# A change to a kernel

A Trainium2 kernel in raw Bass. Each change is traced through the code before it is run; then its result is given, and at the end why.

## The inputs

From the reference program:

~~~python
D_MODEL = 1024
BATCH = 1
SEQ = 1024
DEPTH = 1
D_MIX = D_MODEL
D_SGU = D_MIX // 2
SGU_GROUPS = 4
SGU_GROUP_DIM = D_SGU // SGU_GROUPS
CHUNK = 128
N_HEADS = 8
HEAD_DIM = (D_MIX - D_SGU) // N_HEADS
N_KV_HEADS = 2
GQA_GROUP = N_HEADS // N_KV_HEADS
ROT_DIM = HEAD_DIM // 4
ROPE_THETA = 500000.0
IDX_HEADS = 8
IDX_DIM = 64
TOPK_MAX = 256
Q_BLOCK = 128
D_FF = 4 * D_MODEL
EPS = 1e-6
COL_SIZES = (D_SGU, D_SGU,
             N_HEADS * HEAD_DIM,
             N_KV_HEADS * HEAD_DIM,
             N_KV_HEADS * HEAD_DIM,
             IDX_HEADS * IDX_DIM,
             IDX_DIM,
             IDX_HEADS)
D_IN = sum(COL_SIZES)
_first_inputs = first_inputs
_narrow_inputs = first_inputs
RWKV_WIDTH = D_MODEL // 2
RWKV_HEAD = 64
RWKV_HEADS = RWKV_WIDTH // RWKV_HEAD
DECAY_LORA = 64
AAA_LORA = 64
GATE_LORA = 128
LNX_EPS = 64e-5
DECAY_SCALE = math.exp(-0.5)
SSM_WIDTH = D_MODEL // 2
SSM_GROUP = 16
SSM_GROUPS = SSM_WIDTH // SSM_GROUP
SSM_STATE = 64
def setup_inputs(seed=0):
    out = dict(first_inputs(seed))
    for name, value in second_inputs(seed + 1).items():
        if name != "x":
            out[name + "_2"] = value
    return out
def setup_inputs(seed=0):
    import zlib
    import numpy as np
    out = dict(_drawn_inputs(seed))
    spreads = {}
    factors = {}
    for name, (base, spread) in spreads.items():
        noise = np.random.default_rng([zlib.crc32(name.encode()), seed]).standard_normal(out[name].shape)
        drawn = base * np.exp(spread * noise) if base else spread * noise
        out[name] = __import__('jax').numpy.asarray(drawn.astype(out[name].dtype))
    for name, factor in factors.items():
        out[name] = (out[name] * factor).astype(out[name].dtype)
    return out
~~~

## The kernel

This version passes the check below. Parts that the changes do not touch are left out, as marked.

~~~python
from contextlib import ExitStack
import numpy as np
import concourse.bass as bass
from concourse import mybir
P = 128
S = 1024
D = 1024
HALF = 512
KT = D // P
NT = S // P
D_SGU = 512
HEADS = 8
# ... lines 13 to 17 left out
WT = W2 // P
CH = 64
SHIFT_TILES = 14
GATE_TILES = 16
SSM_TILES = 16
RING = 4
# ... lines 24 to 37 left out
COLS = [
# ... lines 39 to 44 left out
COL_AT = {}
_n = 0
for _name, _k in COLS:
    COL_AT[_name] = (_n, _k)
# ... lines 49 to 59 left out
class Signal:
    def __init__(self, nc, ctx, name):
        self.sem = nc.alloc_semaphore(name) if ctx is None else ctx.enter_context(nc.semaphore(name))
# ... lines 63 to 66 left out
    def __init__(self, of, base, every=1):
        self.sem, self.of, self.base, self.every = of.sem, of, base, every
    def at(self, count):
        return self.of.n + self.base + self.every * count
class Core:
    def __init__(self, nc, ctx, dram):
        self.nc, self.ctx, self.dram = nc, ctx, dram
        self.names, self.shared, self.passing = {}, {}, None
        self.ring_order, self.ring_turn = [], 0
        self.psum = ctx.enter_context(nc.psum_tensor("psum", [P, 8, HALF], F32))
        self.ring = self.sbuf(ctx, "weight_ring", [P, RING, KT * P])
        self.cols = self.sbuf(ctx, "cols", [P, N_COLS])
# ... lines 79 to 81 left out
        self.setup = self.flag("setup_loaded")
        self.slab_loaded = [self.flag(f"slab_loaded_{i}") for i in range(RING)]
        self.slab_used = self.flag("slab_used")
        self.slab_high = self.flag("slab_high")
        self.slab_split = self.flag("slab_split")
        self.tile_high = self.flag("tile_high")
        self.tile_split = self.flag("tile_split")
        self.part_free = self.flag("part_free")
        self.acc_free = self.flag("acc_free")
        self.posted = self.flag("posted")
# ... lines 92 to 102 left out
        self.load_done = self.flag("load_done")
        self.store_done = self.flag("store_done")
    def sbuf(self, ctx, name, shape, dt=F32):
        n = self.names[name] = self.names.get(name, 0) + 1
        return ctx.enter_context(self.nc.sbuf_tensor(name if n == 1 else f"{name}_{n}", shape, dt))
    def turn_of_ring(self):
        turn, self.ring_turn = self.ring_turn, self.ring_turn + 1
        return 0 < turn < len(self.ring_order), (self.ring_order + [None])[min(turn + 1, len(self.ring_order))]
# ... lines 111 to 114 left out
    def pair(self, ctx, name, shape):
        return [self.sbuf(ctx, name + part, shape, F32R)[:] for part in ("_high", "_low")]
    def shared_flag(self, name):
        if name not in self.shared:
            self.shared[name] = Signal(self.nc, self.ctx, name)
        return self.shared[name]
    def flag(self, name):
        if self.passing is None:
            return Signal(self.nc, self.ctx, name)
        self.passing.append(Signal(self.nc, None, name))
        return self.passing[-1]
    def stay_busy(self, pe, bank, times):
        for _ in range(times):
            pe.matmul(self.psum[:, bank, 0:P], self.const("ident"), self.const("ident"), start=True, stop=True)
# ... lines 129 to 132 left out
    def col(self, name, t=0, n=1):
        at = COL_AT[name][0] + t
        return self.cols[:, at:at + n]
    def const(self, name):
        at, n = CONST_AT[name]
        return self.consts[:, at:at + n]
class Chain:
    def __init__(self, eng, of):
        self.eng, self.of, self.n = eng, of, of.n
    def step(self, ins):
        ins.then_inc(self.of.sem, 1)
        self.n += 1
        return self.n
    def wait(self, n=None):
        self.eng.wait_ge(self.of.sem, self.n if n is None else n)
    def __call__(self, ins):
        self.step(ins)
        self.wait()
def load_setup(nc, K):
    with nc.Block() as block:
        @block.sync
        def _(sp):
            sp.dma_start(K.cols[:], K.dram["cols"]).then_inc(K.setup.sem, 16)
            sp.dma_start(K.consts[:], K.dram["consts"]).then_inc(K.setup.sem, 16)
            sp.wait_ge(K.setup.sem, 32)
        @block.tensor
        def _(pe):
            pe.sem_inc(K.slab_used.sem, RING)
        @block.scalar
        def _(act):
            act.sem_inc(K.acc_free.sem, 2)
            act.sem_inc(K.posted.sem, 2)
    K.setup.n = 32
def split(dve, chain, x, high, low):
    sem, value = chain
    dve.tensor_copy(high, x).then_inc(sem, 1)
    dve.wait_ge(sem, value)
    return dve.tensor_tensor(out=low, in0=x, in1=high.bitcast(F32), op=ALU.subtract)
def round_tile(act, K, k, x, high):
    act.activation(high[:, k, :], x[:, k, :], ACT.Copy).then_inc(K.tile_high.sem, 1)
def rest_of_tile(dve, K, high0, k, x, high, low):
# ... lines 174 to 182 stand in the diff
    weights, cols = after
    for last in range(total - RING, total):
# ... lines 185 to 335 stand in the diff
    with ExitStack() as ctx:
        sq = K.sbuf(ctx, "squares", [P, 2, S])
        odd = K.sbuf(ctx, "odd_squares", [P, S])
        root = K.sbuf(ctx, "root", [P, S])
        pairs = tiles // 2
        odd0, pair0 = K.odd_ready.n, K.pair_summed.n
        sq0, used0, root0, scale0, scaled0 = (K.sq_ready.n, K.sq_used.n, K.root_ready.n,
                                              K.scale_ready.n, K.scaled.n)
        with nc.Block() as block:
            if side or store is not None:
                @block.sync
                def _(sp):
                    if side:
                        sp.dma_start(side[0], side[1]).then_inc(K.load_done.sem, 16)
                        K.load_done.n += 16
                        sp.wait_ge(K.load_done.sem, K.load_done.n)
                    if store is not None:
                        for t in range(tiles):
                            sp.wait_ge(K.scaled.sem, scaled0 + t + 1)
                            sp.dma_start(store[:, t, :], out[:, t, :]).then_inc(K.store_done.sem, 16)
                        K.store_done.n += 16 * tiles
                        sp.wait_ge(K.store_done.sem, K.store_done.n)
            @block.scalar
            def _(act):
                for p in range(pairs):
                    if p >= 2:
                        act.wait_ge(K.sq_used.sem, used0 + p - 1)
                    act.activation(sq[:, p % 2, :], src[:, 2 * p, :], ACT.Square).then_inc(K.sq_ready.sem, 1)
                act.wait_ge(K.sq_used.sem, used0 + pairs)
                act.activation(root[:], K.psum[:, 4:6, :], ACT.Ln, scale=1.0 / size, bias=K.col(eps)) \
# ... lines 366 to 368 left out
                if bias is not None:
                    for t in range(tiles):
                        act.wait_ge(K.scaled.sem, scaled0 + t + 1)
                        ins = act.activation(out[:, t, :], out[:, t, :], ACT.Identity, bias=bias(t))
                        ins.then_inc(K.act_done.sem, 1)
            @block.tensor
            def _(pe):
                for p in range(pairs):
                    pe.wait_ge(K.pair_summed.sem, pair0 + p + 1)
                    for h in range(2):
                        mm = pe.matmul(K.psum[:, 4 + h, :], K.const("ones"),
                                       sq[:, p % 2, h * HALF:(h + 1) * HALF],
                                       start=(p == 0), stop=(p == pairs - 1))
                    mm.then_inc(K.sq_used.sem, 1)
# ... lines 383 to 403 left out
                def _(pool):
                    for t in range(1, tiles, 2):
                        pool.wait_ge(K.scaled.sem, scaled0 + t + 1)
                        pool.tensor_tensor(out=out[:, t, :], in0=src[:, t, :], in1=add[:, t, :], op=ALU.add)
# ... lines 408 to 418 left out
        def _(sp):
            for to, of in pairs:
                sp.dma_start(to, of).then_inc(K.load_done.sem, 16)
                K.load_done.n += 16
            sp.wait_ge(K.load_done.sem, K.load_done.n)
# ... lines 424 to 440 left out
def opening(nc, K, x, of, cos, sin, room, w_val):
    LATER = 2 * KT
    psum = K.psum
    with ExitStack() as ctx:
# ... lines 445 to 448 left out
        landed = [K.shared_flag(f"landed_{n}") for n in range(4)]
        landed0 = [f.n for f in landed]
        row_kept, w_val_landed = K.shared_flag("mod_row_kept"), K.shared_flag("w_val_landed")
        used0, loaded0, load0 = K.slab_used.n, [f.n for f in K.slab_loaded], K.load_done.n
        sq0, sq_used0, root0, dve0, act0, pe0 = (f.n for f in (K.sq_ready, K.sq_used, K.root_ready, K.dve_done,
                                                               K.act_done, K.pe_done))
        _, after = K.turn_of_ring()
        at = {}
        with nc.Block() as block:
            @block.sync
            def _(sp):
                sp.dma_start(pos_i[:], K.dram["positions"].broadcast_to([P, S])).then_inc(K.load_done.sem, 16)
                for half in range(2):
                    tiles = slice(4 * half, 4 * half + 4)
                    sp.dma_start(x[:, tiles, :], of[:, tiles, :]).then_inc(landed[half].sem, 16)
                for s in range(LATER):
                    sp.wait_ge(K.slab_used.sem, used0 + s + 1)
                    sp.dma_start(K.ring[:, s % RING, :], K.dram["w_ada"][s]).then_inc(K.slab_loaded[s % RING].sem, 16)
                sp.dma_start(w_val, K.dram["w_val"]).then_inc(w_val_landed.sem, 16)
                prefetch(sp, K, after, used0, LATER)
            @block.tensor
            def _(pe):
# ... lines 471 to 477 left out
                pe.wait_ge(K.slab_used.sem, used0 + RING + KT)
                for k in range(KT):
                    s = KT + k
                    pe.wait_ge(K.slab_loaded[s % RING].sem, loaded0[s % RING] + 16 * (s // RING + 1))
# ... lines 482 to 498 left out
            def _(dve):
# ... lines 500 to 509 left out
                for k in range(KT):
# ... lines 511 to 514 left out
                    else:
                        dve.wait_ge(K.slab_used.sem, used0 + RING + k)
                        ins = dve.scalar_tensor_tensor(out=part, in0=w, scalar=silu_c[:, k:k + 1], in1=part,
# ... lines 518 to 535 left out
            def _(act):
# ... lines 537 to 550 left out
                act.activation(root, psum[:, 4:6, :].rearrange("p b f -> p (b f)"), ACT.Ln, scale=1.0 / D,
                               bias=K.col("eps")).then_inc(K.root_ready.sem, 1)
# ... lines 553 to 560 left out
        for f, many in ((landed[0], 16), (landed[1], 16), (K.load_done, 16), (K.slab_used, LATER), (K.sq_ready, KT),
                        (K.sq_used, KT), (K.pe_done, 2), (K.act_done, 3), (K.root_ready, 2), (row_kept, 1),
                        (w_val_landed, 16)):
# ... lines 564 to 566 left out
def rotated_product(nc, K, x, parts, rot, cos, sin, room, val, w_idx, w_val):
    N = 10
    weights = K.dram["w_rot"]
    high, low = parts
    psum = K.psum
    used0, loaded0 = K.slab_used.n + RING, [f.n for f in K.slab_loaded]
    ahead, after = K.turn_of_ring()
    assert ahead
    with ExitStack() as ctx:
        w_high = K.sbuf(ctx, "weight_high", [P, 2, KT * P], F32R)
        w_low = K.sbuf(ctx, "weight_low", [P, 2, KT * P], F32R)
        turned = room[:, 0:2 * S].rearrange("p (a s) -> p a s", a=2)
        slots = [room[:, 2 * S:3 * S], room[:, 3 * S:4 * S], rot[:, N - 2, :], rot[:, N - 1, :]]
        landed = [K.shared_flag(f"landed_{n}") for n in range(4)]
        landed0 = [f.n for f in landed]
        mod_added, values_made, values_copied = K.shared_flag("mod_added"), K.pe_done, K.dve_done
        LATER = 4 * KT
        high0, split0, tile0, xhigh0, kept0 = K.slab_high.n, K.slab_split.n, K.tile_split.n, K.tile_high.n, K.acc_free.n + 2
# ... lines 585 to 590 left out
        with nc.Block() as block:
            @block.sync
            def _(sp):
                def load(t):
                    sp.wait_ge(K.slab_split.sem, split0 + t - RING + 1)
                    sp.dma_start(K.ring[:, t % RING, :], weights[t]).then_inc(K.slab_loaded[t % RING].sem, 16)
# ... lines 597 to 646 left out
            def _(act):
                for k in range(KT):
                    round_tile(act, K, k, x, high)
                for t in range(N):
                    wait_used(act, t)
                    if t == N - 2:
                        act.wait_ge(mod_added.sem, mod_added.n + LATER)
                    act.activation(rot[:, t, :], two(2 * (t % 2)), ACT.Copy).then_inc(K.acc_free.sem, 1)
            @block.vector
            def _(dve):
# ... lines 657 to 678 left out
                def add_mod(q):
# ... lines 680 to 684 left out
                    else:
                        dve.wait_ge(mod_added.sem, mod_added.n + q)
                        ins = dve.scalar_tensor_tensor(out=to, in0=slots[q % 4], scalar=weight, in1=to, op0=ALU.mult,
# ... lines 688 to 708 left out
    for f, many in ((mod_added, LATER), (values_made, NT), (values_copied, NT)) + tuple((f, 16 * LATER // 4) for f in landed):
# ... lines 710 to 716 left out
SIGNED = 2
# ... lines 718 to 725 left out
        psum = K.psum
# ... lines 727 to 732 left out
            def _(pe):
                for i, (b, h) in enumerate(steps):
                    if i >= BANKS:
                        pe.wait_ge(relu_done, i - BANKS + 1)
                    rows, n = slice((h % 2) * HD, (h % 2 + 1) * HD), (b + 1) * P
                    for lo in range(0, n, HALF):
                        w = min(HALF, n - lo)
                        mm = pe.matmul(psum[:, 2 * (i % BANKS) + lo // HALF, 0:w],
                                       rot[rows, QI + h // 2, b * P:(b + 1) * P], rot[rows, KI, lo:lo + w],
                                       start=True, stop=True)
                    mm.then_inc(scores_ready, 1)
            @block.scalar
            def _(act):
                for i, (b, h) in enumerate(steps):
                    act.wait_ge(scores_ready, i + 1)
                    if i >= RELUS:
                        act.wait_ge(score_added, i - RELUS + 1)
                    n = (b + 1) * P
                    act.activation(relu[:, i % RELUS, 0:n], keys(2 * (i % BANKS), n), ACT.Relu, scale=HD ** -0.5) \
                        .then_inc(relu_done, 1)
# ... lines 753 to 783 left out
    high, low = parts
# ... lines 785 to 789 left out
    ahead, after = K.turn_of_ring()
# ... lines 791 to 794 left out
        w_high = K.sbuf(ctx, "weight_high", [P, 2, KT * P], F32R)
        w_low = K.sbuf(ctx, "weight_low", [P, 2, KT * P], F32R)
        above = K.sbuf(ctx, "above", [P, 2, S], mybir.dt.uint8)
        signs = K.sbuf(ctx, "signs", [P, SIGNED, S], mybir.dt.bfloat16)
        count = K.sbuf(ctx, "count", [P, TILES])
        below = K.sbuf(ctx, "below_zero", [P, TILES])
        most, side, grow = (K.sbuf(ctx, n, [P, SIGNED]) for n in ("most_less", "side", "to_next"))
        take, sign, test, top = (ints(n, [P, TILES]) for n in ("bit_taken", "sign_bits", "test_bits", "top_bit"))
        step = ints("step_bits", [P, 31, TILES])
        w = K.sbuf(ctx, "w_spatial", [P, 4, P])
        bias = K.sbuf(ctx, "b_spatial", [P, 4, P])
        ms = K.sbuf(ctx, "mean_squares", [P, NT, 4])
        marks = K.sbuf(ctx, "marks", [P, (SCORED[NARROW] + 1) * P])[:]
        mixed = rot[:, 7:9, :].rearrange("p o (b f) -> p (o b) f", b=2)
# ... lines 809 to 811 left out
        used0, loaded0, load0 = K.slab_used.n, [f.n for f in K.slab_loaded], K.load_done.n
# ... lines 813 to 818 left out
        slab_high, high0 = K.slab_high.sem, K.slab_high.n
        with nc.Block() as block:
            @block.sync
            def _(sp):
                sp.dma_start(w[:], K.dram["w_spatial"]).then_inc(K.load_done.sem, 16)
                sp.dma_start(bias[:], K.dram["b_spatial"].broadcast_to([P, 4, P])).then_inc(K.load_done.sem, 16)
                for s in range(RING, slabs):
                    sp.wait_ge(K.slab_used.sem, used0 + s + 1)
                    sp.dma_start(K.ring[:, s % RING, :], K.dram["w_u"][s - RING]) \
                        .then_inc(K.slab_loaded[s % RING].sem, 16)
                prefetch(sp, K, after, used0, slabs)
# ... lines 830 to 1123 left out
        count, need = K.sbuf(ctx, "count", [P, 1]), K.sbuf(ctx, "ties_needed", [P, 1])
        turned = K.sbuf(ctx, "p_turned_sbuf", [P, 2, NT, 2, 4, P])
        low = K.sbuf(ctx, "minus_max", [P, 2, HEADS])
        total = K.sbuf(ctx, "exp_sum", [P, SUMS, HEADS])
# ... lines 1128 to 1137 left out
        psum = K.psum
# ... lines 1139 to 1165 left out
            def _(pool):
                pool.memset(power[:], -0.5).then_inc(power_set, 1)
                pool.wait_ge(power_set, 1)
                for a in range(NT):
                    m = ms[:, a % 2:a % 2 + 1]
                    pool.wait_ge(mean_made, a + 1)
                    pool.tensor_tensor(out=m, in0=m, in1=power[:], op=ALU.pow).then_inc(inverted, 1)
# ... lines 1173 to 1354 left out
                def store(a):
                    b = order[a]
                    dve.wait_ge(y_turned, a + 1)
                    dve.tensor_tensor(out=out[:, :, b * P:(b + 1) * P],
                                      in0=psum[:, VALUES + a % 2, :].rearrange("p (j t) -> p j t", t=P),
                                      in1=K.col("g_out_attn", 0, 4).unsqueeze(2).broadcast_to([P, 4, P]),
                                      op=ALU.mult).then_inc(y_stored, 1)
# ... lines 1362 to 1395 left out
def mix_and_ffn(nc, K, x_twin, room_twin, hid_twin, weights, x_from, w_up, w_down, gain, bias, first, x_dram, kept, out=None):
# ... lines 1397 to 1399 left out
    ahead, after = K.turn_of_ring()
    assert ahead
    halves = (slice(0, HALF), slice(HALF, S))
    (x, x_operand), (room, room_operand), (hid_b, hid_operand) = x_twin, room_twin, hid_twin
    psum = K.psum
    ones = K.const("ones")
    used0, loaded0 = K.slab_used.n + RING, [f.n for f in K.slab_loaded]
# ... lines 1407 to 1417 left out
    for who, many in SQUARES:
        begin.append(len(takers))
        for _ in range(many):
# ... lines 1421 to 1436 left out
    for n, (what, _) in enumerate(steps):
# ... lines 1438 to 1443 left out
        parts, parts_operand = K.twin(ctx, "weight_parts", [P, 4 * KT * P])
        late, late_operand = K.twin(ctx, "late_terms", [P, 2 * KT * HALF])
        stage = K.sbuf(ctx, "stage", [P, 5 * HALF])
# ... lines 1447 to 1481 left out
        rounded0, split0, load0 = pair_rounded.n + MIX, pair_split.n + MIX, K.load_done.n
# ... lines 1483 to 2216 left out
                def step(ins):
                    made[0] += 1
                    ins.then_inc(tmp_made.sem, 1)
# ... lines 2220 to 2566 left out
    for f, many in ((w_rounded, SLABS + 2 * PAIRS + STEPS), (w_split, SLABS + 2 * PAIRS + STEPS),
                    (pair_rounded, OPERANDS + 5 + STEPS), (pair_split, OPERANDS + 5 + STEPS),
                    (product, len(order) + tiles_by[-1]), (kept_by_act, 3 * PAIRS + 3 * OUTS), (relus_done, 4 * PAIRS),
                    (hidden_made, 4 * PAIRS), (h_made, 2 * KT), (h_shifted, 2 * KT if first else 0), (t_made, 4), (x_stored, 32),
                    (w_added_up, 3 * PAIRS + w_adds_by[-1]), (seeded, PAIRS), (c_made, 2 * PAIRS + 4 * OUTS), (t_hid, 3 * PAIRS),
                    (early_added, 0 if first else 3 * OUTS),
# ... lines 2573 to 2600 left out
    dram = K.dram
    high, low = parts
    gate, bonus = h[:, 0:WT, :], h[:, WT:2 * WT, :]
    N = SHIFT_TILES + GATE_TILES
    psum = K.psum
    used0, loaded0 = K.slab_used.n + RING, [f.n for f in K.slab_loaded]
    high0, split0, tile0, xhigh0 = K.slab_high.n, K.slab_split.n, K.tile_split.n, K.tile_high.n
# ... lines 2608 to 2610 left out
    ahead, after = K.turn_of_ring()
# ... lines 2612 to 2632 left out
        w_high = K.sbuf(ctx, "weight_high", [P, 2, KT * P], F32R)
        w_low = K.sbuf(ctx, "weight_low", [P, 2, KT * P], F32R)
# ... lines 2635 to 2642 left out
        dt, are, small, em, theta, turns, cos, sin, half, t0, t1, nr, ar, ai, rden, cr, ci = (
            buf(n, (P, M)) for n in (
                "dt", "are", "dt_are", "expm1", "theta", "theta_turns", "cos_theta", "sin_theta", "sin_half", "s5_t0",
                "s5_t1", "nr", "abar_re", "abar_im", "rden", "coef_re", "coef_im"))
# ... lines 2647 to 2655 left out
        rest = flat[:, 2 * M * P + 2 * M * PW * 16:]
# ... lines 2657 to 2660 left out
        product = spare[:, 0:M * PW * 16].rearrange("p (s m c) -> p s m c", s=M, m=PW)
# ... lines 2662 to 2710 left out
                def mix(n):
                    t, to = SHIFT_ORDER[n], zm[:, room_of(n), 1:S]
                    dve.wait_ge(K.acc_free.sem, free0 + n + 1)
                    dve.scalar_tensor_tensor(out=to, in0=banks(n).rearrange("p b f -> p (b f)")[:, 0:S - 1],
                                             scalar=K.col("mu", t), in1=to, op0=ALU.mult, op1=ALU.add) \
                        .then_inc(K.posted.sem, 1)
# ... lines 2717 to 2729 left out
                    done(("before", j, g), dve.tensor_tensor(out=tmp[:, g, :], in0=run[:, g, :], in1=rate[:, g, :],
                                                             op=ALU.subtract))
# ... lines 2732 to 2944 left out
                def load(n):
                    sp.wait_ge(K.slab_split.sem, split0 + n - RING + 1)
                    sp.dma_start(K.ring[:, n % RING, :],
                                 dram["w_shift"][SHIFT_ORDER[n]] if n < SHIFT_TILES else dram["w_gates"][n - SHIFT_TILES]) \
                        .then_inc(K.slab_loaded[n % RING].sem, 16)
# ... lines 2950 to 3055 left out
                        pe.wait_ge(act_sem, act_at["gate", j - 2, g])
# ... lines 3057 to 3109 left out
                                pe.wait_ge(act_sem, act_at["gate", WT - 1, 1])
# ... lines 3111 to 3142 left out
                    act.wait_ge(pe_sem, pe_at["gate", j, g])
                    done(("gate", j, g), act.activation(gate[:, j, at(g)], psum[:, 4 + (2 * j + g) % 4, :], ACT.Copy))
                def drain(j, g):
                    act.wait_ge(pe_sem, pe_at["rates", j, g])
                    if j:
                        act.wait_ge(dve_sem, dve_at["b", j - 1, g])
                    done(("rate", j, g), act.activation(rate[:, g, :], psum[:, 4, :], ACT.Sigmoid, bias=K.col("w0", j)))
                    done(("a", j, g), act.activation(a[:, g, :], psum[:, 5, :], ACT.Sigmoid, bias=K.col("a0", j)))
# ... lines 3151 to 3157 left out
                    act.wait_ge(dve_sem, dve_at["before", j, g])
# ... lines 3159 to 3223 left out
    for f, many in ((K.slab_used, N), (K.slab_high, N), (K.slab_split, N), (K.tile_high, KT), (K.tile_split, KT),
                    (K.acc_free, N), (K.posted, SHIFT_TILES), (K.load_done, 32 + 16 * LOADS), (win_turned, 2), (lag_made, 2), (stage_copied, 16),
                    (skip_added, 2), (stage_stored, 64), (made_stored, 32), (K.pe_done, len(PE_EVENTS)),
                    (K.act_done, len(ACT_EVENTS)), (decay_stored, 32 * WT),
                    (early[0], EARLY * WT), (early[1], EARLY * WT), (late[0], LATE * WT), (late[1], LATE * WT),
                    (gates_stored[0], 8 * GATE_TILES), (gates_stored[1], 8 * GATE_TILES)):
# ... lines 3230 to 3232 left out
def rwkv_chunks(nc, K, parts_dram, con, decay, y, bonus, gate, room, more_room, u_tokens, u_dram):
    H, LEVELS = HEADS, 4
    with ExitStack() as ctx:
# ... lines 3236 to 3295 left out
        with nc.Block() as block:
# ... lines 3297 to 3635 left out
            def _(dve):
# ... lines 3637 to 3703 left out
                def norm(n):
# ... lines 3705 to 3709 left out
                    for j in range(WT):
                        ins = dve.scalar_tensor_tensor(out=at[:, j, :], in0=at[:, j, :], scalar=K.col("lnx_w", j),
# ... lines 3712 to 3760 left out
            def _(pool):
# ... lines 3762 to 3776 left out
                def decays(n):
                    if n:
                        pool.wait_ge(m_made, n)
                    for c in range(2):
                        ins = pool.tensor_tensor(
# ... lines 3782 to 3802 left out
BLOCK = 8
PW = BLOCK + 1
def u2_tokens(nc, K, parts, room, con, decay, decay_dram):
# ... lines 3806 to 3809 left out
    with ExitStack() as ctx:
# ... lines 3811 to 3818 left out
        high0, split0, ready0, copied0 = K.slab_high.n, K.slab_split.n, K.pe_done.n, K.act_done.n
# ... lines 3820 to 3859 left out
            def _(act):
                for m in range(BLOCK):
                    act.wait_ge(K.pe_done.sem, ready0 + m + 1)
                    act.activation(stage[:, :, m, :], K.psum[:, m, :].rearrange("p (n c) -> p n c", c=16), ACT.Copy) \
                        .then_inc(K.act_done.sem, 1)
# ... lines 3865 to 3873 left out
def rwkv_output(nc, K, out, y, parts, g_a, gate_dram, s5, s5_dram, u_dram):
# ... lines 3875 to 3877 left out
    weights = K.dram["w_rwkv_proj"]
    high, low = parts
    psum = K.psum
    used0, loaded0 = K.slab_used.n + RING, [f.n for f in K.slab_loaded]
    high0, split0, tile0, xhigh0 = K.slab_high.n, K.slab_split.n, K.tile_split.n, K.tile_high.n
    free0, gated0, load0, pool0 = K.acc_free.n + 2, K.posted.n + 2, K.load_done.n, K.pool_done.n
    ahead, after = K.turn_of_ring()
    assert ahead
    LOADS = 2 + 2 * B
    with ExitStack() as ctx:
        w_high = K.sbuf(ctx, "weight_high", [P, 2, WT * P], F32R)
        w_low = K.sbuf(ctx, "weight_low", [P, 2, WT * P], F32R)
        landed = [K.shared_flag(f"landed_{n}") for n in range(4)]
        landed0 = [f.n for f in landed]
# ... lines 3892 to 3895 left out
        with nc.Block() as block:
# ... lines 3897 to 3918 left out
            def _(pool):
                pool.wait_ge(K.tile_split.sem, tile0 + WT)
                pool.wait_ge(K.slab_split.sem, split0 + 2)
                pool.memset(toeplitz, 0.0).then_inc(K.pool_done.sem, 1)
            @block.tensor
            def _(pe):
                K.stay_busy(pe, 7, 4)
                for n in range(N):
# ... lines 3927 to 3929 left out
                    for k in range(WT):
                        if n == 0:
                            pe.wait_ge(K.tile_split.sem, tile0 + k + 1)
                        cols = slice(k * P, (k + 1) * P)
# ... lines 3934 to 3940 left out
            def _(act):
                for k in range(WT):
                    round_tile(act, K, k, y, high)
                for n in range(N):
                    wait_used(act, n)
                    act.activation(out[:, n, :], banks(n).rearrange("p b f -> p (b f)"), ACT.Copy) \
                        .then_inc(K.acc_free.sem, 1)
            @block.vector
            def _(dve):
# ... lines 3950 to 3959 left out
                for n in range(N):
# ... lines 3961 to 3964 left out
                    dve.tensor_tensor(out=out[:, n, :], in0=out[:, n, :], in1=g_a[:, n, :], op=ALU.mult) \
                        .then_inc(K.posted.sem, 1)
# ... lines 3967 to 3972 left out
def ssm_blocks(nc, K, s5, u, y):
# ... lines 3974 to 3976 left out
    with ExitStack() as ctx:
# ... lines 3978 to 3983 left out
        (u_turned, u_copied, v_ready, out_ready, out_copied, y_turned, y_made) = (K.flag(n).sem for n in (
# ... lines 3985 to 3990 left out
        with nc.Block() as block:
# ... lines 3992 to 4032 left out
            def _(pe):
# ... lines 4034 to 4064 left out
                def add_states(four):
                    if four == 0:
                        pe.wait_ge(q_landed.sem, q_landed.n + 16)
                    for o in range(2):
                        pe.wait_ge(K.dve_done.sem, at["states", four, o])
                        for g in range(2):
                            rows = slice(g * HD, (g + 1) * HD)
# ... lines 4072 to 4101 left out
                K.stay_busy(pe, 0, 6)
# ... lines 4103 to 4120 left out
                        by_token = y[:, four, :].rearrange("p (b m) -> p m b", m=B)
                        act.activation(by_token[:, 4 * half:4 * half + 4, :],
                                       psum[:, 6 + half, :].rearrange("p (m b) -> p m b", m=4), ACT.Gelu) \
                            .then_inc(y_made, 1)
                for n in range(2 * QUADS):
                    copy_u(n)
                for four in range(QUADS):
                    copy_out(four)
                    make_y(four)
# ... lines 4130 to 4157 stand in the diff
        full, narrow = KT * P, WT * P
# ... lines 4159 to 4165 stand in the diff
        K.passing = []
        x_t = dram["x"].rearrange("(t p) s -> p t s", p=P)
        merged, merged_operand = K.twin(ctx, "merged", [P, KT, S])
        with ExitStack() as proj:
            rot = K.sbuf(proj, "q_k_qi_ki", [P, 10, S])
            val = K.sbuf(proj, "values", [P, NT, P])
            w_idx = K.sbuf(proj, "w_idx", [P, NT, HEADS])
            score = K.sbuf(proj, "score", [P, score_at(NT)])
            bits = K.sbuf(proj, "bit_table", [P, 2, 31], I32)
# ... lines 4175 to 4177 left out
            with ExitStack() as inner:
                parts = K.pair(inner, "h", [P, KT, S])
                with ExitStack() as angles:
# ... lines 4181 to 4194 left out
        with ExitStack() as mid:
            x2 = K.twin(mid, "x2", [P, KT, S])
            o, o_operand = K.twin(mid, "o", [P, FT // 2, HALF])
            mix_and_ffn(nc, K, x2, (merged, merged_operand), (o, o_operand), dram["w_out"], x_t, dram["w_ff1"], dram["w_ff2"], lambda t: K.mod[:, 32 + t:33 + t],
                      lambda t: K.mod[:, 24 + t:25 + t], True, x3, kept[0], lambda t: K.col("norm1_g", t))
# ... lines 4200 to 4202 left out
        gate_dram = nc.dram_tensor("ssm_gate_dram", (GATE_TILES, P, S), F32).ap()
# ... lines 4204 to 4206 left out
        gate, bonus = merged[:, 0:WT, :], merged[:, WT:2 * WT, :]
        with ExitStack() as split_h:
            parts = K.pair(split_h, "h", [P, KT, S])
            shift_and_features(nc, K, o[:].rearrange("p (t a) f -> p t (a f)", a=2), merged, parts, parts_dram, decay_dram, gate_dram, mag, s5_dram)
# ... lines 4211 to 4214 left out
        with ExitStack() as sm:
            y = K.sbuf(sm, "y", [P, WT, S])
            with ExitStack() as rw:
                M = SSM_TILES
# ... lines 4219 to 4231 left out
            yb = K.sbuf(sm, "yb", [P, KT, S])
# ... lines 4233 to 4269 left out
def lay_out(x):
# ... lines 4271 to 4290 left out
    cols = np.concatenate([columns(vec[name]) for name, _ in COLS], axis=1)
# ... lines 4292 to 4342 left out
def kernel(**inputs):
# ... lines 4344 to 4347 left out
    dram = {k[3:]: nc.dram_tensor(k, a.shape, mybir.dt.from_np(a.dtype), kind="ExternalInput").ap()
            for k, a in arrays.items()}
    name, shape = _OUT
    dram["out"] = nc.dram_tensor(name, shape, F32, kind="ExternalOutput").ap()
# ... lines 4352 to 4354 left out
~~~

## The check

Each version is built for the chip and then run in the instruction-level simulator with its race detector on. The run must end, and the outputs must be finite and agree with the reference within bounds. A version can fail by a data race, a semaphore race, a deadlock, NaN or inf, wrong values, a read of memory that it has not written, or a refusal by the build. The simulator fills memory that was never written with NaN and refuses most reads of bytes that still belong to an earlier tile.

## Change 1, to the kernel above

~~~diff
--- before.py
+++ after.py
@@ -174,9 +174,6 @@
     dve.wait_ge(K.tile_high.sem, high0 + k + 1)
     dve.tensor_tensor(out=low[:, k, :], in0=x[:, k, :], in1=high[:, k, :].bitcast(F32), op=ALU.subtract) \
         .then_inc(K.tile_split.sem, 1)
-def first_slabs(sp, K, weights, cols):
-    for slot in range(RING):
-        sp.dma_start(K.ring[:, slot, 0:cols], weights[slot]).then_inc(K.slab_loaded[slot].sem, 16)
 def prefetch(sp, K, after, used0, total):
     if after is None:
         return
@@ -185,151 +182,6 @@
         slot = last % RING
         sp.wait_ge(K.slab_used.sem, used0 + RING + last + 1)
         sp.dma_start(K.ring[:, slot, 0:cols], weights[slot]).then_inc(K.slab_loaded[slot].sem, 16)
-def dense(nc, K, weights, n_tiles, kg, kt, rhs, width, step, on="scalar", post=None, parts=None, to_split=None,
-          side=None, before=None, store=None, stored=None, start=None):
-    un = 4 if kg == 1 else 2
-    loops, rest = n_tiles // un, n_tiles % un
-    per = un * kg
-    spans = [(lo, min(HALF, width - lo)) for lo in range(0, width, HALF)]
-    used0, accfree0, post0 = K.slab_used.n, K.acc_free.n, K.posted.n
-    high0, split0, tile0 = K.slab_high.n, K.slab_split.n, K.tile_split.n
-    loaded0 = [s.n for s in K.slab_loaded]
-    uses = per // RING
-    total = n_tiles * kg
-    psum = K.psum
-    ahead, after = K.turn_of_ring()
-    def acc(j):
-        b = 2 * (j % 2)
-        return psum[:, b:b + len(spans), 0:spans[0][1]]
-    def over_tiles(eng, tile, peel=0):
-        if loops - peel > 0:
-            with eng.Fori(0, loops - peel) as i:
-                for j in range(un):
-                    tile(i, j)
-        for t in range(max(0, loops - peel) * un, n_tiles):
-            tile(t // un, t % un)
-    with ExitStack() as ctx:
-        if parts:
-            w_high = K.sbuf(ctx, "weight_high", [P, 2, kt * P], F32R)
-            w_low = K.sbuf(ctx, "weight_low", [P, 2, kt * P], F32R)
-        block = ctx.enter_context(nc.Block())
-        @block.sync
-        def _(sp):
-            def load(i, j):
-                for s in range(j * kg, (j + 1) * kg):
-                    if isinstance(i, int) and i * per + s + RING >= total:
-                        continue
-                    sp.wait_ge(K.slab_used.sem, i * per + (used0 + RING + s + 1))
-                    sp.dma_start(K.ring[:, s % RING, 0:kt * P], weights[i * per + (s + RING)]) \
-                        .then_inc(K.slab_loaded[s % RING].sem, 16)
-                if store:
-                    sp.wait_ge(K.acc_free.sem, i * un + (accfree0 + 2 + j + 1))
-                    store(sp, i * un + j, j % 2)
-            if not ahead:
-                first_slabs(sp, K, weights, kt * P)
-            for to, of in side or []:
-                sp.dma_start(to, of).then_inc(K.load_done.sem, 16)
-            if store:
-                for sem in stored[0]:
-                    sp.sem_inc(sem, 16)
-            over_tiles(sp, load, peel=1)
-            prefetch(sp, K, after, used0, total)
-            if store:
-                for sem in stored[0]:
-                    sp.wait_ge(sem, stored[1])
-            if side:
-                sp.wait_ge(K.load_done.sem, K.load_done.n + 16 * len(side))
-        @block.tensor
-        def _(pe):
-            def tile(i, j):
-                pe.wait_ge(K.acc_free.sem, i * un + (accfree0 + j + 1))
-                for g in range(kg):
-                    s = j * kg + g
-                    slot = s % RING
-                    if parts:
-                        pe.wait_ge(K.slab_split.sem, i * per + (split0 + s + 1))
-                    else:
-                        pe.wait_ge(K.slab_loaded[slot].sem,
-                                   i * (16 * uses) + (loaded0[slot] + 16 * (s // RING + 1)))
-                    for k in range(kt):
-                        if to_split is not None and s == 0:
-                            pe.wait_ge(K.tile_split.sem, tile0 + k + 1)
-                        at = slice(k * P, (k + 1) * P)
-                        passes = [(K.ring[:, slot, at], rhs)]
-                        if parts:
-                            high, low = tiles_of(parts[0]), tiles_of(parts[1])
-                            passes = [(w_high[:, s % 2, at], high), (w_high[:, s % 2, at], low),
-                                      (w_low[:, s % 2, at], high)]
-                        for m, (w, x) in enumerate(passes):
-                            for h, (lo, n) in enumerate(spans):
-                                mm = pe.matmul(psum[:, 2 * (j % 2) + h, 0:n], w, x(g * kt + k, lo, n),
-                                               start=(g == 0 and k == 0 and m == 0),
-                                               stop=(g == kg - 1 and k == kt - 1 and m == len(passes) - 1))
-                    mm.then_inc(K.slab_used.sem, 1)
-            if to_split is not None:
-                K.stay_busy(pe, 7, 6)
-            over_tiles(pe, tile)
-            if post:
-                K.stay_busy(pe, 7, 22)
-        def drain(eng):
-            def tile(i, j):
-                if post:
-                    eng.wait_ge(K.posted.sem, i * un + (post0 + j + 1))
-                eng.wait_ge(K.slab_used.sem, i * per + (used0 + RING + (j + 1) * kg))
-                eng.wait_ge(K.setup.sem, 32)
-                if before:
-                    before(eng, i, j)
-                step(eng, acc(j), i * un + j, j % 2).then_inc(K.acc_free.sem, 1)
-            over_tiles(eng, tile)
-        if on == "scalar":
-            @block.scalar
-            def _(act):
-                if to_split is not None:
-                    for k in range(kt):
-                        round_tile(act, K, k, to_split, parts[0])
-                drain(act)
-        if on == "vector":
-            @block.vector
-            def _(dve):
-                drain(dve)
-        if post or parts:
-            @block.vector
-            def _(dve):
-                def split_slab(i, s):
-                    slot = s % RING
-                    dve.wait_ge(K.slab_used.sem, i * per + (used0 + RING + s - 1))
-                    dve.wait_ge(K.slab_loaded[slot].sem, i * (16 * uses) + (loaded0[slot] + 16 * (s // RING + 1)))
-                    split(dve, (K.slab_high.sem, i * per + (high0 + s + 1)), K.ring[:, slot, 0:kt * P],
-                          w_high[:, s % 2, :], w_low[:, s % 2, :]).then_inc(K.slab_split.sem, 1)
-                def finish(i, j):
-                    if parts:
-                        for s in range(j * kg + 1, (j + 1) * kg + 1):
-                            if not isinstance(i, int) or i * per + s < total:
-                                split_slab(i, s)
-                    if post:
-                        dve.wait_ge(K.acc_free.sem, i * un + (accfree0 + 2 + j + 1))
-                        dve.wait_ge(K.setup.sem, 32)
-                        post(dve, i * un + j, j % 2).then_inc(K.posted.sem, 1)
-                if parts:
-                    split_slab(0, 0)
-                if to_split is not None:
-                    for k in range(kt):
-                        rest_of_tile(dve, K, K.tile_high.n, k, to_split, parts[0], parts[1])
-                if start:
-                    start(dve)
-                over_tiles(dve, finish, peel=1 if parts else 0)
-    K.load_done.n += 16 * len(side or [])
-    K.slab_used.n += total
-    K.acc_free.n += n_tiles
-    K.posted.n += n_tiles if post else 0
-    K.slab_high.n += total if parts else 0
-    K.slab_split.n += total if parts else 0
-    K.tile_high.n += kt if to_split is not None else 0
-    K.tile_split.n += kt if to_split is not None else 0
-    for slot in range(RING):
-        K.slab_loaded[slot].n += 16 * sum(1 for s in range(total) if s % RING == slot)
-def tiles_of(x):
-    return lambda k, lo, n: x[:, k, lo:lo + n]
 def rms_norm(nc, K, ctx, src, tiles, out, gain, bias=None, add=None, size=None, eps="eps",
              side=None, store=None):
     size = size or tiles * P
@@ -4130,28 +3982,141 @@
     table_landed.n += 16
     q_landed.n += 16
 def combine(nc, K, ya, yb, ys, gate, gate_dram):
-    dram = K.dram
+    N, ACCS, width = 2 * KT, 3, WT * P
+    LAST = N - 1
+    used0, accfree0, post0 = K.slab_used.n, K.acc_free.n + 2, K.posted.n + 2
+    high0, split0, xhigh0, tile0 = K.slab_high.n, K.slab_split.n, K.tile_high.n, K.tile_split.n
+    loaded0 = [f.n for f in K.slab_loaded]
+    landed = [K.shared_flag(f"landed_{n}") for n in range(4)]
+    landed0 = [f.n for f in landed]
+    psum = K.psum
+    weights = [K.dram["w_glu"][n // 2 + KT * (n % 2)] for n in range(N)]
+    ahead, after = K.turn_of_ring()
+    assert ahead
+    def bias(t, half):
+        return K.col("b_glu", t + half * KT)
+    def halves(x):
+        return x.rearrange("p (b f) -> p b f", b=2)
     with ExitStack() as ctx:
-        stage = K.sbuf(ctx, "sigmoid", [P, 2, 2, HALF])
-        gated, mixed = K.flag("glu_gated"), K.flag("glu_mixed")
-        def bias(t, half):
-            return K.cols[:, bass.ds(t + COL_AT["b_glu"][0] + half * KT, 1)]
-        parts = K.pair(ctx, "ys", [P, WT, S])
-        def mix(dve, t, j):
-            tile = yb[:, bass.ds(t, 1), :].rearrange("p o (b f) -> p (o b) f", b=2)
-            g = gate[:, bass.ds(t, 1), :].rearrange("p o (b f) -> p (o b) f", b=2)
-            to = ya[:, bass.ds(t, 1), :].rearrange("p o (b f) -> p (o b) f", b=2)
-            dve.tensor_tensor(out=tile, in0=tile, in1=g, op=ALU.mult).then_inc(gated.sem, 1)
-            dve.wait_ge(gated.sem, t + 1)
-            dve.tensor_tensor(out=tile, in0=tile, in1=stage[:, j], op=ALU.mult).then_inc(mixed.sem, 1)
-            dve.wait_ge(mixed.sem, t + 1)
-            return dve.tensor_tensor(out=to, in0=to, in1=tile, op=ALU.add)
-        dense(nc, K, dram["w_glu"][0:KT], KT, 1, WT, None, S,
-              lambda eng, acc, t, j: eng.activation(yb[:, bass.ds(t, 1), :], acc, ACT.Identity, bias=bias(t, 0)),
-              parts=parts, to_split=ys, side=[(gate[:], gate_dram)])
-        dense(nc, K, dram["w_glu"][KT:2 * KT], KT, 1, WT, None, S,
-              lambda eng, acc, t, j: eng.activation(stage[:, j], acc, ACT.Sigmoid, bias=bias(t, 1)), post=mix,
-              parts=parts)
+        stage = K.sbuf(ctx, "sigmoid", [P, 2, S])
+        w_high = K.sbuf(ctx, "weight_high", [P, 2, width], F32R)
+        w_low = K.sbuf(ctx, "weight_low", [P, 2, width], F32R)
+        high, low = K.pair(ctx, "ys", [P, WT, S])
+        gated, mixed, half_ready, half_passed = (K.flag(n).sem for n in (
+            "glu_gated", "glu_mixed", "last_half_ready", "last_half_passed"))
+        def acc(n):
+            return psum[:, 2 * (n % ACCS):2 * (n % ACCS) + 2, :]
+        with nc.Block() as block:
+            @block.sync
+            def _(sp):
+                for q in range(4):
+                    sp.dma_start(gate[:, 2 * q:2 * q + 2, :], gate_dram[:, 2 * q:2 * q + 2, :]).then_inc(landed[q].sem, 16)
+                for n in range(RING, N):
+                    sp.wait_ge(K.slab_split.sem, split0 + n - RING + 1)
+                    sp.dma_start(K.ring[:, n % RING, 0:width], weights[n]).then_inc(K.slab_loaded[n % RING].sem, 16)
+                prefetch(sp, K, after, used0, N)
+            @block.tensor
+            def _(pe):
+                def product(n, h, k, left, x, first, last):
+                    return pe.matmul(acc(n)[:, h, :], left[:, n % 2, k * P:(k + 1) * P], x[:, k, h * HALF:(h + 1) * HALF],
+                                     start=first, stop=last)
+                def slab(n):
+                    if n >= ACCS:
+                        pe.wait_ge(K.acc_free.sem, accfree0 + n - ACCS + 1)
+                    pe.wait_ge(K.slab_split.sem, split0 + n + 1)
+                    for k in range(WT):
+                        for m, (left, x) in enumerate(((w_high, high), (w_high, low), (w_low, high))):
+                            for h in range(2):
+                                mm = product(n, h, k, left, x, k == 0 and m == 0, k == WT - 1 and m == 2)
+                    mm.then_inc(K.slab_used.sem, 1)
+                def first_slab():
+                    for k in range(WT):
+                        pe.wait_ge(K.tile_high.sem, xhigh0 + k + 1)
+                        if k == 0:
+                            pe.wait_ge(K.slab_high.sem, high0 + 1)
+                        for h in range(2):
+                            product(0, h, k, w_high, high, k == 0, False)
+                        if k == 0:
+                            pe.wait_ge(K.slab_split.sem, split0 + 1)
+                        for h in range(2):
+                            product(0, h, k, w_low, high, False, False)
+                        pe.wait_ge(K.tile_split.sem, tile0 + k + 1)
+                        for h in range(2):
+                            mm = product(0, h, k, w_high, low, False, k == WT - 1)
+                    mm.then_inc(K.slab_used.sem, 1)
+                def last_slab():
+                    pe.wait_ge(K.acc_free.sem, accfree0 + LAST - ACCS + 1)
+                    pe.wait_ge(K.slab_split.sem, split0 + N)
+                    for h in range(2):
+                        for k in range(WT):
+                            for m, (left, x) in enumerate(((w_high, high), (w_high, low), (w_low, high))):
+                                mm = product(LAST, h, k, left, x, k == 0 and m == 0, k == WT - 1 and m == 2)
+                        mm.then_inc(K.slab_used.sem if h else half_ready, 1)
+                K.stay_busy(pe, 7, 4)
+                first_slab()
+                for n in range(1, LAST):
+                    slab(n)
+                last_slab()
+                K.stay_busy(pe, 7, 10)
+            @block.scalar
+            def _(act):
+                for k in range(WT):
+                    round_tile(act, K, k, ys, high)
+                for n in range(LAST):
+                    t = n // 2
+                    act.wait_ge(K.slab_used.sem, used0 + RING + n + 1)
+                    if n % 2 == 0:
+                        act.activation(halves(yb[:, t, :]), acc(n), ACT.Identity, bias=bias(t, 0)).then_inc(K.acc_free.sem, 1)
+                    else:
+                        if t >= 2:
+                            act.wait_ge(K.posted.sem, post0 + t - 1)
+                        act.activation(halves(stage[:, t % 2, :]), acc(n), ACT.Sigmoid, bias=bias(t, 1)) \
+                            .then_inc(K.acc_free.sem, 1)
+                act.wait_ge(K.posted.sem, post0 + KT - 2)
+                act.wait_ge(half_ready, 1)
+                act.activation(stage[:, 1, 0:HALF], acc(LAST)[:, 0, :], ACT.Sigmoid, bias=bias(KT - 1, 1)).then_inc(half_passed, 1)
+                act.wait_ge(K.slab_used.sem, used0 + RING + N)
+                act.activation(stage[:, 1, HALF:S], acc(LAST)[:, 1, :], ACT.Sigmoid, bias=bias(KT - 1, 1)) \
+                    .then_inc(K.acc_free.sem, 1)
+            @block.vector
+            def _(dve):
+                def split_slab(n):
+                    dve.wait_ge(K.slab_loaded[n % RING].sem, loaded0[n % RING] + 16 * (n // RING + 1))
+                    if n >= 2:
+                        dve.wait_ge(K.slab_used.sem, used0 + RING + n - 1)
+                    split(dve, (K.slab_high.sem, high0 + n + 1), K.ring[:, n % RING, 0:width], w_high[:, n % 2, :],
+                          w_low[:, n % 2, :]).then_inc(K.slab_split.sem, 1)
+                def gate_value(t):
+                    dve.wait_ge(landed[t // 2].sem, landed0[t // 2] + 16)
+                    dve.wait_ge(K.acc_free.sem, accfree0 + 2 * t + 1)
+                    dve.tensor_tensor(out=yb[:, t, :], in0=yb[:, t, :], in1=gate[:, t, :], op=ALU.mult).then_inc(gated, 1)
+                def mix(t, cols, count):
+                    dve.wait_ge(gated, t + 1)
+                    dve.tensor_tensor(out=yb[:, t, cols], in0=yb[:, t, cols], in1=stage[:, t % 2, cols], op=ALU.mult) \
+                        .then_inc(mixed, 1)
+                    dve.wait_ge(mixed, count)
+                    return dve.tensor_tensor(out=ya[:, t, cols], in0=ya[:, t, cols], in1=yb[:, t, cols], op=ALU.add)
+                split_slab(0)
+                for k in range(WT):
+                    rest_of_tile(dve, K, xhigh0, k, ys, high, low)
+                split_slab(1)
+                for n in range(LAST):
+                    if n + 2 < N:
+                        split_slab(n + 2)
+                    if n % 2 == 0:
+                        gate_value(n // 2)
+                    else:
+                        dve.wait_ge(K.acc_free.sem, accfree0 + n + 1)
+                        mix(n // 2, slice(0, S), n // 2 + 1).then_inc(K.posted.sem, 1)
+                dve.wait_ge(half_passed, 1)
+                mix(KT - 1, slice(0, HALF), KT)
+                dve.wait_ge(K.acc_free.sem, accfree0 + N)
+                mix(KT - 1, slice(HALF, S), KT + 1).then_inc(K.posted.sem, 1)
+    for f, many in ((K.slab_used, N), (K.acc_free, N), (K.posted, KT), (K.slab_high, N), (K.slab_split, N),
+                    (K.tile_high, WT), (K.tile_split, WT)) + tuple((f, 16) for f in landed):
+        f.n += many
+    for slot in range(RING):
+        K.slab_loaded[slot].n += 16 * (N // RING)
 def build(nc, dram):
     with ExitStack() as ctx:
         K = Core(nc, ctx, dram)
@@ -4159,7 +4124,7 @@
         K.ring_order = [
             (dram["w_ada"], full), (dram["w_rot"], full), (dram["w_v"], full),
             (dram["w_out"], full), ([dram["w_shift"][t] for t in SHIFT_ORDER], full), (dram["w_u2"], full),
-            (dram["w_rwkv_proj"], narrow), (dram["w_glu"][0:KT], narrow), (dram["w_glu"][KT:2 * KT], narrow),
+            (dram["w_rwkv_proj"], narrow), ([dram["w_glu"][n // 2 + KT * (n % 2)] for n in range(2 * KT)], narrow),
             (dram["w_out2"], full),
         ]
         load_setup(nc, K)
~~~

### Trace

1. Hunks in order.
 - `first_slabs` goes.
 - `dense` and `tiles_of` go.
 - `combine` is rewritten as one 16-slab block: accumulators in PSUM banks 0-5, bank 7 for `stay_busy`, `stage`, `w_high`, `w_low`, `high`/`low`, four `landed` flags and four new flags, with counters `slab_used`, `acc_free`, `posted`, `slab_high`, `slab_split`, `tile_high`, `tile_split`, `slab_loaded`.
 - In `build`, `ring_order` merges its two `w_glu` entries into one interleaved list.

2. Removed names. Does anything else call `dense`, `first_slabs` or `tiles_of`? Each other ring entry has a stage of its own: `opening`, `rotated_product`, the `w_v` stage, `mix_and_ffn`, the shift stage, `u2_tokens`, `rwkv_output`. No printed line outside the removed code and old `combine` names them. Some bodies are left out, so this closes on printed lines only.

3. Ring order. Entries are now 0..8: `w_rwkv_proj` is 6, glu 7, `w_out2` 8. Old `combine` took two turns (7, 8); the new one takes one, with `after` = entry 8. `rwkv_output` at turn 6 prefetches entry 7 with `weights[slot]`: n = 0, 1, 2, 3 gives w_glu 0, 8, 1, 9. New `weights[n]` uses the same formula, `n // 2 + KT * (n % 2)`. A Python list is already used for `w_shift`. Width 4·128 = 512 matches `narrow`.

4. Loads. For n = 4, sync waits `split0 + 1`: slab 0 fully split, and the ring is read only by the splitter now. For n = 15 it waits `split0 + 12`, slab 11, the same slot 3. Vector waits `loaded0 + 16 * (n // RING + 1)`, so slab 4 needs 32 on slot 0. Could two DMAs on one slot's semaphore be in flight together? Load n+4 follows the split of n, which waited for load n in full. `prefetch` waits `used0 + RING + 13` for last = 12, after slab 12. Each slot gets 4·16 = 64, equal to `16 * (N // RING)`.

5. Weight halves. `split_slab(2)` waits `used0 + RING + 1`, slab 0 finished on TensorE; `split_slab(15)` waits +14, slab 13. Both overwrite the half those slabs read. Slabs 0 and 1 follow the block boundary. Within `split`, the subtract waits `slab_high` before reading `high`, so the read after write on VectorE has its semaphore, which the Trainium skill's VectorE page demands.

6. First slab. Each k waits `tile_high` k+1, at k = 0 also `slab_high` +1 before `w_high` and `slab_split` +1 before `w_low`; `tile_split` k+1 precedes the `low` operand. `start` is true only for k = 0 in the `w_high`/`high` product, once per bank. After all four k, `high` and `low` are complete for every later slab. Three products per k and h are present, so the sum matches the normal slab.

7. Accumulators. `acc(n)` is banks 2(n%3), +1. Slab 3 waits `accfree0 + 1`; slab 14 waits +12, slab 11 drained; slab 15 waits +13, slab 12 drained, banks 0-1. Is `accfree0` offset right? `load_setup` increments `acc_free` by 2 without counting it in `n`, hence `n + 2`, as `rwkv_output` has it. `posted` likewise.

8. Last slab: ScalarE reads bank 0 while TensorE still writes bank 1. The Trainium skill's PSUM page puts collisions at one bank × quadrant, and matmuls complete in program order, so `half_ready` on the last h = 0 matmul covers bank 0. The second half waits `used0 + RING + 16`. The next TensorE writes go to bank 7, away from ScalarE.

9. Stage slots. Sigmoid for t writes `stage[:, t % 2]` after `post0 + t - 1`, meaning mix(t-2) has finished. t = 2 waits 1; t = 6 waits 5, mix(4). For t = 7 the wait is `post0 + 6`, mix(5), which was the last reader of slot 1. Slot 0 with mix(6) is untouched.

10. VectorE arithmetic.
 - `gate_value(0)` waits `landed[0]` +16 and `accfree0 + 1`; `gate_value(7)` waits `landed[3]` and +15. Slices of two tiles over q = 0..3 cover all 8.
 - mix(0) waits `accfree0 + 2`, `gated` 1, `mixed` 1; mix(6) waits 14, 7, 7.
 - The last tile makes `mixed` 8 then 9, waited as `KT` and `KT + 1`; `gated` 8 is met at n = 14.
 - Each `yb` slice is read after its writer's semaphore.

11. The first-half add of tile 7 carries no increment. Could a consumer of `ya` overtake it? Nothing else in this block reads `ya`; a later stage starts after this `nc.Block()`. The printed `rms_norm` pool add also has no increment in its printed chain, so the block end is what orders both. In addition the second-half add follows it on VectorE's strict FIFO queue. No printed line shows a consumer before the block ends.

12. Deadlock. VectorE order: split 0, rest of tiles, split 1, then at n: split n+2, then drain work for n. Split 2 needs slab 0, which needs split 0 and the tiles. At n = 1, split 3 needs slab 1 (split 1 done), and mix(0) needs ScalarE slab 1. At n = 7, split 9 needs slab 7, which needs split 7 (n = 5) and `acc_free` for slab 4. ScalarE at slab 5 needs mix(0), done at VectorE n = 1. At slab 15's first half it needs mix(5), VectorE n = 11, ahead of the `half_passed` wait. Every dependency points earlier.

13. Counters at the end: `slab_used` 15+1, `acc_free` 15+1 (the first half goes to `half_passed`), `posted` 7+1, splits 16, tiles 4, `landed` 16 each. All equal the added constants. The four fresh flags come from `K.flag`, whose counts begin at 0 as old `gated` did.

14. Removed waits: `load_done` is replaced by the four `landed` waits, all consumed by VectorE. The `setup` wait is covered by sync's wait of 32 inside `load_setup`'s own block. The `posted`/`acc_free` offset of 2 is rewritten consistently.

15. Space and shapes. `stage` is 8 KiB, the weight halves 4 + 4 KiB, the `ys` pair 32 KiB: 48 KiB, the same as the old peak with one `dense` open. `halves(yb[:, t, :])` is [P, 2, 512], equal to `acc(n)`. Does `gate_dram` slice in three dimensions? The old DMA paired it whole with the 3-D `gate[:]`; the call line is left out. Operands are 128-partition SBUF and F32R matmul inputs as before; a span is 512 fp32, one bank.

16. Weighing. The riskiest new access is ScalarE's read of bank 0 during the last slab, closed by `half_ready` on the h = 0 group's last matmul and by the separate bank; next is the uncounted half add, closed by the block boundary. No fault emerged, and the remaining doubt lies in left-out callers and in `gate_dram`'s shape. The forecast is that this version passes.

Verdict before the run: it passes the check (chance of passing: 90 in 100).

### Result

The version passed the check.

## Why change 1 passed

A near version failed with a semaphore race:

~~~text
SemaphoreRace: PE (I-22019) increments semaphore 105:slab_used from 111 to 112 and is not ordered after SP (I-21588)'s wait for it >= 111, which can be met by PE (I-21992) (incremented it to 111) and also by this update: on hardware the wait may pass after either.
~~~

From that version to this one:

~~~diff
--- before.py
+++ after.py
@@ -4052,6 +4052,5 @@
                             for m, (left, x) in enumerate(((w_high, high), (w_high, low), (w_low, high))):
                                 mm = product(LAST, h, k, left, x, k == 0 and m == 0, k == WT - 1 and m == 2)
-                        mm.then_inc(half_ready, 1)
-                    pe.sem_inc(K.slab_used.sem, 1)
+                        mm.then_inc(K.slab_used.sem if h else half_ready, 1)
                 K.stay_busy(pe, 7, 4)
                 first_slab()
@@ -4075,9 +4074,9 @@
                             .then_inc(K.acc_free.sem, 1)
                 act.wait_ge(K.posted.sem, post0 + KT - 2)
-                for h in range(2):
-                    act.wait_ge(half_ready, h + 1)
-                    act.activation(stage[:, 1, h * HALF:(h + 1) * HALF], acc(LAST)[:, h, :], ACT.Sigmoid, bias=bias(KT - 1, 1)) \
-                        .then_inc(half_passed, 1)
-                act.sem_inc(K.acc_free.sem, 1)
+                act.wait_ge(half_ready, 1)
+                act.activation(stage[:, 1, 0:HALF], acc(LAST)[:, 0, :], ACT.Sigmoid, bias=bias(KT - 1, 1)).then_inc(half_passed, 1)
+                act.wait_ge(K.slab_used.sem, used0 + RING + N)
+                act.activation(stage[:, 1, HALF:S], acc(LAST)[:, 1, :], ACT.Sigmoid, bias=bias(KT - 1, 1)) \
+                    .then_inc(K.acc_free.sem, 1)
             @block.vector
             def _(dve):
@@ -4110,8 +4109,8 @@
                         dve.wait_ge(K.acc_free.sem, accfree0 + n + 1)
                         mix(n // 2, slice(0, S), n // 2 + 1).then_inc(K.posted.sem, 1)
-                for h in range(2):
-                    dve.wait_ge(half_passed, h + 1)
-                    ins = mix(KT - 1, slice(h * HALF, (h + 1) * HALF), KT + h)
-                ins.then_inc(K.posted.sem, 1)
+                dve.wait_ge(half_passed, 1)
+                mix(KT - 1, slice(0, HALF), KT)
+                dve.wait_ge(K.acc_free.sem, accfree0 + N)
+                mix(KT - 1, slice(HALF, S), KT + 1).then_inc(K.posted.sem, 1)
     for f, many in ((K.slab_used, N), (K.acc_free, N), (K.posted, KT), (K.slab_high, N), (K.slab_split, N),
                     (K.tile_high, WT), (K.tile_split, WT)) + tuple((f, 16) for f in landed):
~~~

The easiest place to break was the last slab, whose two halves are signalled separately while `slab_used` still has to count slabs in order.

The near version ended it with `pe.sem_inc(K.slab_used.sem, 1)`. Its message names PE I-22019, taking 111 to 112, against SP's wait for 111. I-22019 is the `sem_inc`: it comes 27 instructions after I-21992, and `last_slab` issues two waits, 24 matmuls and then that increment, where an ordinary `slab` would give a gap of 26. The increment brings the block to its end at `used0 + RING + 16`, so 112 is slab 15 and 111 is slab 14. SP's wait for 111 is `prefetch` at last = 14, which waits for `used0 + RING + 15`.

The rule in the message is that a wait must not be meetable by a second update that is ordered neither after the wait nor after the increments the wait counts. The Trainium skill's PSUM page explains why this one is unordered: a sequencer instruction waits only for earlier work to be dispatched. The waits in `last_slab` do not help, since they prove only that slab 12 was drained and slab 15 was split, which requires slab 13.

Here `mm.then_inc(K.slab_used.sem if h else half_ready, 1)` puts the count on the last matmul. Matmuls complete in program order, so slab 14's increment comes first. ScalarE's last `acc_free` increment likewise rides on its second `activation`, after `act.wait_ge(K.slab_used.sem, used0 + RING + N)`.

The trace in hindsight. The forecast was right. Step 8 decided most: it used program-order completion to justify `half_ready`, and step 13 recounted `slab_used` as 15+1. Neither asked whether the last `slab_used` increment was attached to a matmul or issued by the sequencer, nor tested `prefetch`'s wait at last = 14 against it, which is the risk the near run exposed. Step 2's claims about other callers and about `u2_tokens` as a ring stage, and step 15's `gate_dram` shape, rested partly on left-out lines; the pass settles, for the simulator, that they do no harm. It also supports step 11's uncounted half add there, but nothing about a chip.

To carry over. When a slab's completion is split into half signals, check that the remaining total count is incremented by the last matmul itself and not by a separate `sem_inc` that nothing orders after the preceding increment or after the wait for it, and test it against every wait for the preceding value.
